# A change to a kernel

A Trainium2 kernel in raw Bass. Each change is traced through the code before it is run; then its result is given, and at the end why.

## The inputs

From the reference program:

~~~python
D_MODEL = 1024
BATCH = 1
SEQ = 256
DEPTH = 1
CHUNK = 64
Q_BLOCK = 128
EPS = 1e-6
D_ATTN = D_MODEL // 2
HEAD_DIM = 64
N_HEADS = D_ATTN // HEAD_DIM
N_IDX_HEADS = 4
IDX_DIM = 64
TOPK_MAX = 256
D_POOL = D_MODEL // 2
POOL_WINDOWS = (2, 4, 8, 16)
N_POOL_GROUPS = len(POOL_WINDOWS)
POOL_GROUP_DIM = D_POOL // N_POOL_GROUPS
N_BRANCH = 2
N_EXPERTS = 32
TOP_K_EXPERTS = 4
D_EXPERT = D_MODEL
SWIGLU_LIMIT = 7.0
SWIGLU_ALPHA = 1.702
_WIDTHS = (D_ATTN, D_ATTN, D_ATTN, N_IDX_HEADS * IDX_DIM, IDX_DIM, N_IDX_HEADS, D_POOL, N_BRANCH * D_MODEL)
D_IN_PROJ = sum(_WIDTHS)
SPLIT_OFFSETS = tuple(int(v) for v in np.cumsum(_WIDTHS)[:-1])
kernel_name = "hybrid_dsa_pool_moe_block"
_drawn_inputs = setup_inputs
def setup_inputs(seed: int = 0) -> dict:
    key = jax.random.key(seed)
    ks = jax.random.split(key, 20)
    f32 = jnp.float32
    nrm = lambda k, shape, s: jax.random.normal(k, shape, f32) * s
    return {
        "x": nrm(ks[0], (BATCH, SEQ, D_MODEL), 1.0),
        "attn_norm_g": 1.0 + nrm(ks[1], (DEPTH, D_MODEL), 0.05),
        "w_in": nrm(ks[2], (DEPTH, D_MODEL, D_IN_PROJ), D_MODEL ** -0.5),
        "q_norm_g": 1.0 + nrm(ks[3], (DEPTH, HEAD_DIM), 0.05),
        "k_norm_g": 1.0 + nrm(ks[4], (DEPTH, HEAD_DIM), 0.05),
        "pool_w": nrm(ks[5], (DEPTH, N_POOL_GROUPS, POOL_GROUP_DIM, POOL_GROUP_DIM), POOL_GROUP_DIM ** -0.5),
        "pool_b": nrm(ks[6], (DEPTH, D_POOL), 0.02),
        "pool_scale": 1.0 + nrm(ks[7], (DEPTH, D_POOL), 0.05),
        "w_branch_attn": nrm(ks[8], (DEPTH, D_ATTN, D_MODEL), D_ATTN ** -0.5),
        "w_branch_pool": nrm(ks[9], (DEPTH, D_POOL, D_MODEL), D_POOL ** -0.5),
        "w_out": nrm(ks[10], (DEPTH, D_MODEL, D_MODEL), D_MODEL ** -0.5),
        "ffn_norm_g": 1.0 + nrm(ks[11], (DEPTH, D_MODEL), 0.05),
        "router_w": nrm(ks[12], (DEPTH, D_MODEL, N_EXPERTS), D_MODEL ** -0.5),
        "router_b": nrm(ks[13], (DEPTH, N_EXPERTS), 0.01),
        "expert_w1": nrm(ks[14], (DEPTH, N_EXPERTS, D_MODEL, 2 * D_EXPERT), D_MODEL ** -0.5),
        "expert_b1": nrm(ks[15], (DEPTH, N_EXPERTS, 2 * D_EXPERT), 0.02),
        "expert_w2": nrm(ks[16], (DEPTH, N_EXPERTS, D_EXPERT, D_MODEL), D_EXPERT ** -0.5),
        "expert_b2": nrm(ks[17], (DEPTH, N_EXPERTS, D_MODEL), 0.02),
    }
def setup_inputs(seed=0):
    import zlib
    import numpy as np
    out = dict(_drawn_inputs(seed))
    spreads = {}
    factors = {'q_norm_g': 4.13, 'k_norm_g': 3.072, 'expert_b1': 5.503, 'expert_b2': 6.362}
    for name, (base, spread) in spreads.items():
        noise = np.random.default_rng([zlib.crc32(name.encode()), seed]).standard_normal(out[name].shape)
        drawn = base * np.exp(spread * noise) if base else spread * noise
        out[name] = __import__('jax').numpy.asarray(drawn.astype(out[name].dtype))
    for name, factor in factors.items():
        out[name] = (out[name] * factor).astype(out[name].dtype)
    return out
~~~

## The kernel

This version passes the check below. Parts that the changes do not touch are left out, as marked.

~~~python
from contextlib import ExitStack
import concourse.bass as bass
from concourse import mybir
F32 = mybir.dt.float32
I32 = mybir.dt.int32
ALU = mybir.AluOpType
ACT = mybir.ActivationFunctionType
AX_X = mybir.AxisListType.X
P = 128
BANK = 512
EPS = 1e-6
CHUNK = 64
TOPK_MAX = 256
POOL_WINDOWS = (2, 4, 8, 16)
SWIGLU_LIMIT = 7.0
SWIGLU_ALPHA = 1.702
TOP_EXPERTS = 4
NOT_SELECTED = -1.0e30
INADMISSIBLE = -1.0e38
TAKEN = -3.0e38
SLOTS = 64
FIRST_SLOTS = 64
def block_kernel(nc, x, attn_norm_g, w_in, q_norm_g, k_norm_g, pool_w, pool_b, pool_scale,
                 w_branch_attn, w_branch_pool, w_out, ffn_norm_g, router_w, router_b,
                 expert_w1, expert_b1, expert_w2, expert_b2, out):
    _, T, D = x.shape
    HD = q_norm_g.shape[1]
    DA = w_branch_attn.shape[1]
    H = DA // HD
    G = len(POOL_WINDOWS)
    E = router_w.shape[2]
    FE = expert_w2.shape[2]
    IH, ID = 4, 64
    TT = T // P
    KD = D // P
    KA = DA // P
    TOPK = min(TOPK_MAX, T // 4)
    KEYS = [P * (tt + 1) for tt in range(TT)]
    KEY_AT = [0, KEYS[0]]
    KEYS_ALL = sum(KEYS)
    COL_IQ = 3 * DA
    COL_IK = COL_IQ + IH * ID
    COL_IW = COL_IK + ID
    COL_U = COL_IW + IH
    COL_G = COL_U + DA
    W_IDX = COL_U - COL_IQ
    assert T == 2 * P and D == 1024 and DA == BANK and HD == 64 and FE == D and E == 32
    assert P % CHUNK == 0 and 2 * CHUNK == P and TOPK == CHUNK
    (B_IDX, B_K, B_Q, B_V, B_U, B_G0) = range(6)
    B_WA, B_WP, B_WO = B_G0 + 4, B_G0 + 5, B_G0 + 6
    N_BLOCKS = B_WO + 2
    POSITIONS = 6
    RING = 10
    EXTRA = RING
    CHUNK_N = 4096
    W1_ROWS, W2_ROWS = CHUNK_N // (2 * FE), CHUNK_N // D
    W1_CHUNKS, W2_CHUNKS = KD // W1_ROWS, KD // W2_ROWS
    CHUNKS = E * (W1_CHUNKS + W2_CHUNKS)
    SLOT_ORDER = (4, 5, 6, 7, 0, 1, 3, 2, 8, EXTRA, 9)
    BLOCK_PLACE = (9, 5, 6, 0, 1, 8)
# ... lines 61 to 67 stand in the diff
        def sem(name):
            return ctx.enter_context(nc.semaphore(name))
        ring = sb("ring", [P, RING, CHUNK_N])
        def scratch(slot, at, size):
            flat = ring[:, :, :].rearrange("p s n -> p (s n)")
            base = slot * CHUNK_N + at
            return flat[:, base:base + size]
        hT = scratch(HIDDEN, 0, KD * T).rearrange("p (k t) -> p k t", k=KD)
        hS = scratch(HIDDEN, KD * T, 2 * KD * P).rearrange("p (s k t) -> p s k t", s=4, k=KD // 2)
        wide_t = [scratch(SUMS, 2048 * i, 2048).rearrange("p (k n) -> p k n", k=KD // 2) for i in range(2)]
        branch_t = [[scratch(SUMS, 2048 * b + 1024 * i, 1024).rearrange("p (k n) -> p k n", k=KA // 2) for i in range(2)]
                    for b in range(2)]
        gates = scratch(GATES, 0, TT * 2 * D).rearrange("p (a n) -> p a n", a=TT)
        iqT = scratch(GATES, 0, 2 * T).rearrange("p (b t) -> p b t", b=2)
        ikT = scratch(GATES, 512, T)
        relu = scratch(GATES, 768, IH * KEYS_ALL).rearrange("p (h n) -> p h n", h=IH)
        score = scratch(GATES, 2304, KEYS_ALL)
        iwT = score[0:IH, 0:T]
        qT = scratch(GATES, CHUNK_N - KA * T, KA * T).rearrange("p (k t) -> p k t", k=KA)
        probs = [scratch(PROBS, H * KEY_AT[tt], H * KEYS[tt]).rearrange("p (h n) -> p h n", h=H) for tt in range(TT)]
        kT = scratch(PROBS, H * KEYS_ALL, KA * T).rearrange("p (k t) -> p k t", k=KA)
        probsT_early, probsT_late = scratch(PROBS, H * KEYS_ALL, 2 * BANK), scratch(PROBS, 0, 2 * BANK)
        xs = sb("xs", [P, TT, D])
        xn = sb("xn", [P, TT, D])
        work = sb("work", [P, 9, BANK])
        diffT, pooledT, v = (work[:, 1:3], work[:, 3:5], work[:, 5:7])
        squares = [work[:, i] for i in (1, 2, 5, 6)]
        diffT = diffT.rearrange("p a (b t) -> p (a b) t", b=2)
        pooledT = pooledT.rearrange("p a (b t) -> p (a b) t", b=2)
        kn, qn, u = (xn[:, i, :].rearrange("p (a n) -> p a n", a=TT) for i in (0, 1, 0))
        uT = xn[:, 1, :].rearrange("p (g t) -> p g t", g=G)
        sumT = xn[:, 0, :].rearrange("p (g t) -> p g t", g=G)
        attnT = xn[:, 0, :].rearrange("p (k t) -> p k t", k=KA)
        attnS = xn[:, 1, :].rearrange("p (s k t) -> p s k t", s=4, k=KA // 2)
        pooledS = work[:, 1:3, :].rearrange("p a n -> p (a n)").rearrange("p (s k t) -> p s k t", s=4, k=KA // 2)
        mergedT = xn[:, :, :].rearrange("p a (k t) -> p (a k) t", t=T)
        mergedS = work[:, 1:5, :].rearrange("p s (k t) -> p s k t", t=P)
        x1T = work[:, 1:5].rearrange("p a (b t) -> p a b t", b=4)
# ... lines 106 to 111 stand in the diff
        pick = sb("pick", [P, TT, SLOTS])
        put = sb("put", [P, TT, 2 * SLOTS])
        putT = sb("putT", [P, TT * P])
        bias_pick = sb("bias_pick", [P, SLOTS])
        mod_e = sb("mod_e", [P, E])
        b1_rows = sb("b1_rows", [P, BANK])
        ident = sb("ident", [P, P])
        ones = sb("ones", [P, P])
        before = sb("before", [P, P])
        slot_id = sb("slot_id", [P, 2 * SLOTS])
        b2_rows = sb("b2_rows", [P, BANK])
        kept1, kept2, kept5 = work[:, 0], work[:, 7], b2_rows[:, :]
        rw = sb("rw", [P, KD, E])
        rb = sb("rb", [P, E])
        unselected = work[:, 3, 0:KEYS_ALL]
        inv_row = put[:, :, :].rearrange("p a n -> p (a n)")
        gain_rows = pick[0:8, :, :].rearrange("p a n -> p (a n)")
        vec_rows = putT[0:10, 0:P]
        vecs = sb("vecs", [P, 34])
        V_G1, V_PB, V_PS, V_QK, V_G2, V_G2W = 0, 8, 12, 16, 18, 26
        pool_wsb = work[:, 8].rearrange("p (g d) -> p g d", g=G)
        inv_count = sb("inv_count", [P, G, 16])
        top8 = sb("top8", [P, TT, 8])
        stats = sb("stats", [P, 2, 4 * TT])
        head_ss = sb("head_ss", [P, 2 * TT, H])
        eps = sb("eps", [P, 1])
        neg_max = sb("neg_max", [P, TT, H])
        iw = sb("iw", [P, TT, IH])
        max_l = sb("max_l", [P, TT, H])
        den = sb("den", [P, TT, H])
        qk_gain = sb("qk_gain", [P, 1])
        logit = sb("logit", [P, TT, E])
        rt8 = sb("rt8", [P, TT, 8])
        rexp = sb("rexp", [P, TT, E])
        rsum = sb("rsum", [P, TT, 4])
        chosen = sb("chosen", [P, TT, E])
        weight = sb("weight", [P, TT, 4 * E])
        weightT = rw[:, :, :].rearrange("p k n -> p (k n)")
        place = sb("place", [P, TT, E])
        most = sb("most", [1, 8])
        most_i = sb("most_i", [1, 8], I32)
        bank = [ctx.enter_context(nc.psum_tensor(f"bank{i}", [P, BANK], F32)) for i in range(8)]
        acc = bank[0:4]
        ps_gate, ps_lin, ps_out, ps_gather = bank[4:8]
        first_ps = (ps_gather, bank[3])
        x_in = [sem(f"x_in{i}") for i in range(TT)]
        small_in = sem("small_in")
        block_in = [sem(f"block_in{i}") for i in range(POSITIONS)]
        b2_in = sem("b2_in")
        chunk_in = [sem(f"chunk_in{i}") for i in range(RING + 1)]
        HALVES, THIRDS = ((0, 2), (2, 4)), ((0, 2), (2, 3), (3, 4))
        TAIL = {(E - 2, 1): HALVES, (E - 1, 0): HALVES, (E - 1, 1): THIRDS}
        tail_parts = [(e, c, i) for (e, c), parts in TAIL.items() for i in range(len(parts))]
        part_in = [sem(f"part_in{i}") for i in range(len(tail_parts))]
        def tail_in(e, c, i):
            return part_in[tail_parts.index((e, c, i))]
        chunk_used, half_used = sem("chunk_used"), sem("half_used")
        first_gathered, first_hT = sem("first_gathered"), sem("first_hT")
        names = """gain_in idx_late consts inv_ok ident_ok vec_row_ok vec_ps vec_ok x_ss x_rms x_inv inv_diag inv_ps inv_row xT_ps hT_dve hT_act
            idx_ps ik_sb iw_ps idx_sb iw_sb kq_sq kq_ss kq_rms kq_norm dots_ps relu_ok scored mask_ok c21_ok kT_ps kT_sb qT_ps qT_sb logit_ps masked negmax prob_ok uT_ps uT_sb
            gate_sb prob_share probT_ps probT_sb attn_ps attnT_sb diff_ok
            token_sum weight_sum early_sum product_ps kept_sb
            c11_ok c12_ok c22_read c22_ok pooled_ps pooled_sb merge_ok mT_ps mT_sb out_read out_ps x1_ok x1_rms
            x1T_ps x1T_act x1T_dve rw_ok groups_ps groups_sb logits2_ps rt_top rt_exp rt_ok weight_ps weight_ok weightT_sb first_pick place_ps
            most_ok result_dve result_act stored bias_ok""".split()
        s = {n: sem(n) for n in names}
        dve_step, act_step, pool_step = sem("dve_step"), sem("act_step"), sem("pool_step")
        pick_ok, gathered, hTe_ok, gemm1, gate_ok, sig_ok, glu_ok = (
            sem(n) for n in "pick_ok gathered hTe_ok gemm1 gate_ok sig_ok glu_ok".split())
        put_ok, put_ps, put_sb, actT_ps, actT_sb, gemm2, out_ok, lin_ok, rows_ok, rowsT_ps = (
            sem(n) for n in "put_ok put_ps put_sb actT_ps actT_sb gemm2 out_ok lin_ok rows_ok rowsT_ps".split())
        acc_done = sem("acc_done")
        f_w, f_pick, f_ps, f_hT, f_g1, f_gate, f_sig, f_lin, f_half, f_glu, f_actT, f_actTs, f_g2, f_out, f_ids, f_rows, f_rowsT = (
            sem("f_" + n) for n in "w pick ps hT g1 gate sig lin half glu actT actTs g2 out ids rows rowsT".split())
        block = ctx.enter_context(nc.Block())
        class Chain:
# ... lines 188 to 214 left out
            return probs[tt][:, h, :]
        def probT(j):
            return (probsT_late if j in (2, 3) else probsT_early)[:, j % 2 * BANK:(j % 2 + 1) * BANK]
        def quarters(w, rows, cols):
            return [w[:, r * rows:(r + 1) * rows, c * cols:(c + 1) * cols] for r in range(2) for c in range(2)]
        (KQ, VU, GA, GP, WA, WP, WO) = range(7)
        PIECES = 6
        PIECE_BANKS = ((0, 1, 7), (2, 3, 6), (2, 3, 4), (5, 4, 3), (2, 6, 7), (5, 3, 4), (0, 1, 2))
        def piece_weights(p):
            if p < WA or p == WO:
                pair = ((B_K, B_Q), (B_V, B_U), (B_G0, B_G0 + 1), (B_G0 + 2, B_G0 + 3), (), (), (B_WO, B_WO + 1))[p]
                lo, hi = (block_w(i, BANK) for i in pair)
                return lo[:, 0:KD // 2, :], hi[:, 0:KD // 2, :], lo[:, KD // 2:KD, :], hi[:, KD // 2:KD, :]
            return quarters(block_w(B_WA + p - WA, D, KA), KA // 2, BANK)
        def piece_tokens(p):
            a11, a21, a12, a22 = quarters(hT if p < WA else (attnT, pooledT, mergedT)[p - WA], (KA if p in (WA, WP) else KD) // 2, P)
            return a11, a12, a21, a22
        def piece_sums(p):
            if p == WO:
                return [mergedS[:, i] for i in (0, 1, 3, 2)], wide_t
            a, t = (hS, wide_t) if p < WA else ((attnS, pooledS)[p - WA], branch_t[p - WA])
            return [a[:, i] for i in range(4)], t
        PRODUCTS = [(p, n) for p in (KQ, VU) for n in (1, 2, 5, 6, 3, 7, 4)] + [
            (GA, n) for n in (5, 1, 2, 6, 3, 7, 4)] + [(GP, n) for n in (1, 5, 2, 6, 3, 7, 4)] + [
            (WA, n) for n in (1, 5, 2, 6, 3, 7)] + [(WP, 1), (WA, 4)] + [(WP, n) for n in (5, 2, 6, 3, 7, 4)] + [
            (WO, n) for n in (1, 2, 5, 6, 3, 7)]
        WEIGHT_SUMS = ((KQ, 1), (KQ, 2), (KQ, 3), (KQ, 4), (GA, 1), (GA, 2), (GA, 3), (GP, 1), (GA, 4), (GP, 2), (GP, 3), (WA, 1), (WA, 2),
                       (GP, 4), (WP, 1), (WP, 2), (WA, 3), (WP, 3), (WA, 4), (WO, 1), (WP, 4), (WO, 2), (WO, 3), (WO, 4))
        EARLY_SUMS = ((VU, 1), (VU, 2), (VU, 3), (VU, 4))
        KEPT = [(p, n) for p in range(PIECES) for n in ((5, 1, 6) if p == GA else (1, 5, 6))]
        LAST_BANK = {KQ: 7, VU: 3}
        def product_made(p, n):
            return s["product_ps"], PRODUCTS.index((p, n)) + 1
        def weight_summed(p, i):
            if (p, i) in EARLY_SUMS:
                return s["early_sum"], EARLY_SUMS.index((p, i)) + 1
            return s["weight_sum"], WEIGHT_SUMS.index((p, i)) + 1
        def weight_terms(p, i):
            b11, b12, b21, b22 = piece_weights(p)
            t1, t2 = piece_sums(p)[1]
            return ((t1, b12, b11), (t2, b22, t1), (b12, b22, b12), (b21, b21, t2))[i - 1]
        def kept(p, n):
            return s["kept_sb"], KEPT.index((p, n)) + 1
        def gate_cols(p, half):
            return slice((p - GA) * D + half * BANK, (p - GA) * D + (half + 1) * BANK)
        PROB_JOBS = [[(0, 4 * j + i, 0) for i in range(4)] for j in range(2)] + [
            [(1, 2 * j + i // 2, i % 2) for i in range(4)] for j in range(4)]
        PROB_AT = {u: BANK * j + P * i for j, job in enumerate(PROB_JOBS) for i, u in enumerate(job)}
        def w1_chunk(e, c):
            return c if e == 0 else W1_CHUNKS + (e - 1) * (W1_CHUNKS + W2_CHUNKS) + c
        def w2_chunk(e, c):
            at = (e + 1) * (W1_CHUNKS + W2_CHUNKS) - W2_CHUNKS
            return at + c if e == E - 1 else at + W1_CHUNKS + c
        W1_LAST = [w1_chunk(e, W1_CHUNKS - 1) for e in range(E)]
        W2_LAST = [w2_chunk(e, W2_CHUNKS - 1) for e in range(E)]
        TURN = 5
        W1_WIDE, W2_WIDE = TURN + 1, TURN
        PAIRED = range(w1_chunk(W1_WIDE, 0), w1_chunk(E - 1, 0))
        APART = [w2_chunk(e, 0) // 2 for e in range(2 * TURN - 1, E - 2, TURN)]
        SLOT, LANDED, LANDED_AT, counts = [], [], [], [0] * (RING + 1)
        for n in range(CHUNKS):
            if n in PAIRED:
                two = PAIRS[(n - PAIRED.start) // 2 % len(PAIRS)]
                at = n % 2 if n // 2 in APART else 0
                SLOT.append(two[n % 2])
                LANDED_AT.append(two[at])
                counts[two[at]] += 16 if at == n % 2 else 0
            else:
                SLOT.append(SLOT_ORDER[n % (RING + 1)] if n <= EXTRA_LAST + RING else SLOT[n - RING])
                LANDED_AT.append(SLOT[n])
                counts[SLOT[n]] += 32 if n in HALVED else 16
            LANDED.append(counts[LANDED_AT[n]])
        def before_it(n):
            return n - RING - 1 if n <= EXTRA_LAST + RING else n - RING
        def ring_halves(slot):
            return [ring[:, slot, h * CHUNK_N // 2:(h + 1) * CHUNK_N // 2] for h in range(2)]
# ... lines 291 to 299 stand in the diff
        def pair_slot(n):
            assert n in PAIRED and n // 2 not in APART and SLOT[n] + 1 == SLOT[n + 1]
            return ring[:, SLOT[n]:SLOT[n] + 2, :].rearrange("p s n -> p (s n)")
        TURN_CHUNKS = TURN * (W1_CHUNKS + W2_CHUNKS)
        assert TURN_CHUNKS % RING == 0 and (E - 2) % TURN == 0
        def chunk_at(i, n):
            return chunk_halves(n), (chunk_in[LANDED_AT[n]], i * (LANDED[n + TURN_CHUNKS] - LANDED[n]) + LANDED[n])
        def w1_dram(e, c):
            rows = W1_ROWS * P
            return expert_w1[0][bass.ds(e, 1), c * rows:(c + 1) * rows, :].rearrange("a (p k) n -> p (a k n)", p=P)
        def w2_dram(e, c):
            rows = W2_ROWS * P
            return expert_w2[0][bass.ds(e, 1), c * rows:(c + 1) * rows, :].rearrange("a (p k) n -> p (a k n)", p=P)
        def w1_wide(e, b):
            rows = 2 * W1_ROWS * P
            return expert_w1[0][bass.ds(e, 1), b * rows:(b + 1) * rows, :].rearrange("a (p k) n -> p (a k n)", p=P)
        def w2_wide(e):
            return expert_w2[0][bass.ds(e, 1), :, :].rearrange("a (p k) n -> p (a k n)", p=P)
        def every(ap, step, j):
            at = j // step * step * P
            return ap[:, at:at + step * P].rearrange("p (n k) -> p k n", k=step)[:, j % step, :]
        def pairs(ap, h):
            return ap[:, :].rearrange("p (n k) -> p n k", k=KD)[:, :, KD // 2 * h:KD // 2 * (h + 1)]
        PASSES = -(-(T - FIRST_SLOTS) // SLOTS)
        PASS_DMAS = W1_CHUNKS + W2_CHUNKS
        def gather(pe, tt):
            for half in range(2):
                mm = pe.matmul(ps_gather[SLOTS * half:SLOTS * (half + 1), :], pick[:, tt, :],
                               xs[:, tt, half * BANK:(half + 1) * BANK], start=(tt == 0), stop=(tt == TT - 1))
            return mm
        def gather_first(pe, tt, half, blocks=range(4)):
            for j in blocks:
                mm = pe.matmul(first_ps[half][:, j * SLOTS:(j + 1) * SLOTS], every(xs[:, tt, :], W1_ROWS, 4 * half + j), pick[:, tt, :],
                               start=(tt == 0 and j == 0), stop=(tt == TT - 1), skip_group_check=True)
            return mm
        def transpose_rows(pe, step=W1_ROWS):
            for j in range(4):
                mm = pe.transpose(ps_gather[:, j * P:(j + 1) * P], every(rows_e, step, j), ident[:, :])
            return mm
        def transpose_put(pe, dst=ps_out):
            for tt in range(TT):
                mm = pe.transpose(dst[:, tt * P:(tt + 1) * P], put[:, tt, :], ident[:, :])
            return mm
        def up_bias(pe, first=True):
            for q in range(4):
                dst = (ps_gate, ps_lin)[q // 2][SLOTS * (q % 2):SLOTS * (q % 2 + 1), :]
                rows = slice(E * q, E * (q + 1))
                mm = pe.matmul(dst, bias_pick[rows, :], b1_rows[rows, :], start=first, stop=not first, skip_group_check=True)
            return mm
        def up(pe, w, c, rows=range(W1_ROWS), bias_first=True):
            for a in rows:
                k = c * W1_ROWS + a
                at = (k % 4) * P + (k // 4) * SLOTS
                for q in range(4):
                    dst = (ps_gate, ps_lin)[q // 2][SLOTS * (q % 2):SLOTS * (q % 2 + 1), :]
                    col = q * BANK
                    mm = pe.matmul(dst, hTe[:, at:at + SLOTS], w[a][:, col:col + BANK],
                                   start=(k == 0 and not bias_first), stop=(k == KD - 1 and bias_first), skip_group_check=True)
            return mm
        def transpose_act(pe, blocks=range(4), dst=ps_gate):
            for j in blocks:
                mm = pe.transpose(dst[:, j * P:(j + 1) * P], every(act_e, W2_ROWS, j), ident[:, :])
            return mm
        def transpose_act_wide(pe, blocks=range(4), dst=ps_gate, src=act_e):
            for j in blocks:
                mm = pe.transpose(dst[:, j * P:(j + 1) * P], src[:, j * P:(j + 1) * P], ident[:, :])
            return mm
        def copy_act_wide(dst, src, blocks=slice(0, 4)):
            for h in range(2):
                for i in range(2):
                    last = nc.scalar.copy(dst[halves(h), :].rearrange("p (j i s) -> p i j s", i=2, s=SLOTS)[:, i, blocks, :],
                                          src[halves(i), :].rearrange("p (j h s) -> p h j s", h=2, s=SLOTS)[:, h, blocks, :])
            return last
        def down(pe, w, c, rows=range(W2_ROWS), ps=ps_out, actT=actT_e, wide=False):
            for a in rows:
                k = c * W2_ROWS + a
                at = k * SLOTS if wide else (k % 4) * P + (k // 4) * SLOTS
                for half in range(2):
                    col = a % 2 * D + half * BANK
                    mm = pe.matmul(ps[SLOTS * half:SLOTS * (half + 1), :], actT[:, at:at + SLOTS],
                                   w[a // 2][:, col:col + BANK], start=(k == 0), stop=(k == KD - 1))
            return mm
        def scatter(pe, done=None, tiles=range(TT), at=putT, src=out_e):
            for tt in tiles:
                for half in range(2):
                    rows = halves(half)
                    mm = pe.matmul(acc[2 * tt + half][:, :], at[rows, tt * P:(tt + 1) * P], src[rows, :],
                                   start=False, stop=True, skip_group_check=True)
                    if done is not None:
                        mm.then_inc(done, 1)
            return mm
        def inv_x1(tt):
            return stats[:, 1, 2 * tt + 1:2 * tt + 2]
        def build_pick(ids, e):
            for tt in range(TT):
                last = nc.vector.tensor_scalar(pick[:, tt, :], ids[:, 0:SLOTS], place[:, tt, bass.ds(e, 1)], inv_x1(tt),
                                               ALU.is_equal, ALU.mult)
            return last
        def build_put(ids, e):
            for tt in range(TT):
                last = nc.vector.tensor_scalar(put[:, tt, :], ids[:, :], place[:, tt, bass.ds(e, 1)],
                                               weight[:, tt, bass.ds(e, 1)], ALU.is_equal, ALU.mult)
            return last
        def build_bias_pick(e):
            return nc.vector.tensor_copy(bias_pick[:, :], mod_e[:, bass.ds(e, 1)].to_broadcast([P, SLOTS]))
        def rowsT_out(at=V_G2):
            gain = vecs[:, at:at + KD].rearrange("p (h j a) -> p j h a", h=2, a=1).to_broadcast([P, 4, 2, SLOTS])
            return nc.vector.tensor_tensor(hTe.rearrange("p (j h n) -> p j h n", j=4, h=2),
                                           ps_gather[:, :].rearrange("p (j h n) -> p j h n", j=4, h=2), gain, ALU.mult)
        def halves(parity):
            return slice(SLOTS * parity, SLOTS * (parity + 1))
        @block.sync
        def _(sp):
            for tt in range(TT):
                sp.dma_start(xs[:, tt, :], x[0, tt * P:(tt + 1) * P, :]).then_inc(x_in[tt], 16)
            def used(i):
                done, n = {B_IDX: (s["idx_ps"], 2), B_K: product_made(KQ, 4), B_Q: product_made(KQ, 4), B_V: product_made(VU, 4),
                           B_U: product_made(VU, 4), B_G0: product_made(GA, 4), B_G0 + 1: product_made(GA, 4),
                           B_G0 + 2: product_made(GP, 4), B_G0 + 3: product_made(GP, 4), B_WA: product_made(WA, 4),
                           B_WP: product_made(WP, 4)}[i]
                sp.wait_ge(done, n)
            def load_block(i):
                if i == B_IDX:
                    dst, src = block_w(i, W_IDX), w_in[0][:, COL_IQ:COL_U]
                elif i < B_WA:
                    col = {B_K: DA, B_Q: 0, B_V: 2 * DA, B_U: COL_U}.get(i, COL_G + (i - B_G0) * BANK)
                    dst, src = block_w(i, BANK), w_in[0][:, col:col + BANK]
                elif i == B_WA:
                    dst, src = block_w(i, D, KA), w_branch_attn[0]
                elif i == B_WP:
                    dst, src = block_w(i, D, KA), w_branch_pool[0]
                else:
                    half = i - B_WO
                    dst, src = block_w(i, BANK), w_out[0][:, half * BANK:(half + 1) * BANK]
                if i >= POSITIONS:
                    used(i - POSITIONS)
                src = src.rearrange("(k p) n -> p k n", p=P)
                if i == B_IDX:
                    sp.dma_start(dst[:, 0:KD // 2, :], src[:, 0:KD // 2, :]).then_inc(block_in[i % POSITIONS], 16)
                    sp.dma_start(dst[:, KD // 2:KD, :], src[:, KD // 2:KD, :]).then_inc(s["idx_late"], 16)
                else:
                    sp.dma_start(dst, src).then_inc(block_in[i % POSITIONS], 16)
            def load_w1(e, c):
                n = w1_chunk(e, c)
                sp.dma_start(chunk_slot(n), w1_dram(e, c)).then_inc(chunk_in[SLOT[n]], 16)
            def load_w2(e, c):
                n = w2_chunk(e, c)
                sp.dma_start(chunk_slot(n), w2_dram(e, c)).then_inc(chunk_in[SLOT[n]], 16)
            def load_half(n, src, half):
                sp.dma_start(chunk_halves(n)[half], src[:, half * CHUNK_N // 2:(half + 1) * CHUNK_N // 2]).then_inc(chunk_in[SLOT[n]], 16)
            for i in range(N_BLOCKS):
                load_block(i)
# ... lines 452 to 461 stand in the diff
            load_half(w2_chunk(0, 1), w2_dram(0, 1), 0)
            load_w1(1, 2)
            sp.wait_ge(*product_made(WO, 1))
            load_half(w2_chunk(0, 0), w2_dram(0, 0), 0)
            sp.wait_ge(*product_made(WO, 6))
            sp.wait_ge(*weight_summed(WO, 4))
            load_w1(1, 3)
            sp.wait_ge(*product_made(WO, 3))
            load_half(w1_chunk(2, 0), w1_dram(2, 0), 1)
            sp.wait_ge(*product_made(WO, 7))
            load_half(w1_chunk(2, 0), w1_dram(2, 0), 0)
# ... lines 473 to 478 stand in the diff
                e, c = (n - W1_CHUNKS) // (W1_CHUNKS + W2_CHUNKS), (n - W1_CHUNKS) % (W1_CHUNKS + W2_CHUNKS)
                return (True, e + 1, c) if c < W1_CHUNKS else (False, e, c - W1_CHUNKS)
            def wait_used(n):
                is_w1, e, c = chunk_of(n)
                if c == (W1_CHUNKS if is_w1 else W2_CHUNKS) - 1:
                    sp.wait_ge(gemm1 if is_w1 else gemm2, e + 1)
                else:
                    sp.wait_ge(chunk_used, (4 * e - 1 if is_w1 and e else 4 * e + (0 if is_w1 else 6)) + c + 1)
            def load_early(n):
                is_w1, e, c = chunk_of(n)
                src = w1_dram(e, c) if is_w1 else w2_dram(e, c)
                if n in HALVED:
                    sp.wait_ge(half_used, before_it(n) + 1)
                    sp.dma_start(chunk_halves(n)[0], src[:, 0:CHUNK_N // 2]).then_inc(chunk_in[SLOT[n]], 16)
                    wait_used(before_it(n))
                    sp.dma_start(chunk_halves(n)[1], src[:, CHUNK_N // 2:CHUNK_N]).then_inc(chunk_in[SLOT[n]], 16)
# ... lines 495 to 500 stand in the diff
                sp.dma_start(chunk_slot(n), src[:, half * CHUNK_N:(half + 1) * CHUNK_N]).then_inc(chunk_in[LANDED_AT[n]], 16)
            def load_step(i, j):
                e = i * TURN + j
                sp.wait_ge(gemm1, e)
                load_pair(w1_chunk(j + 1, 0), w1_wide(e + 1, 0))
                sp.wait_ge(gemm2, e - 1)
                load_pair(w1_chunk(j + 1, 2), w1_wide(e + 1, 1))
                n, src = w2_chunk(j, 0), w2_wide(e)
                if n // 2 in APART:
                    for c in range(W2_CHUNKS):
                        sp.wait_ge(chunk_used, e * 4 + c)
                        load_last(n + c, src, c)
# ... lines 513 to 519 stand in the diff
                    load_step(i, TURN + j)
            def load_last_w1(e, c):
                load_last(w1_chunk(e, c), w1_wide(e, c // 2), c % 2)
            def load_tail(e, c):
                src = w2_wide(e)[:, c * CHUNK_N:(c + 1) * CHUNK_N]
                for i, (a, b) in enumerate(TAIL[e, c]):
                    sp.dma_start(chunk_slot(w2_chunk(e, c))[:, a * D:b * D], src[:, a * D:b * D]).then_inc(tail_in(e, c, i), 16)
            e = E - 2
            sp.wait_ge(chunk_used, e * 4 - 2)
            load_last_w1(e + 1, 0)
            sp.wait_ge(gemm1, e)
            load_last_w1(e + 1, 1)
            sp.wait_ge(chunk_used, e * 4 - 1)
            load_last_w1(e + 1, 2)
            sp.wait_ge(gemm2, e - 1)
            load_last_w1(e + 1, 3)
            sp.wait_ge(chunk_used, e * 4)
            load_last(w2_chunk(e, 0), w2_wide(e), 0)
            sp.wait_ge(chunk_used, e * 4 + 1)
            load_tail(e, 1)
            sp.wait_ge(chunk_used, e * 4 + 2)
            load_tail(e + 1, 0)
            sp.wait_ge(gemm1, e + 1)
            load_tail(e + 1, 1)
            sp.wait_ge(s["most_ok"], 1)
            most_reg = sp.value_load(most_i[0:1, 0:1], min_val=0, max_val=T)
            with sp.If(most_reg > FIRST_SLOTS):
                with sp.Fori(0, PASSES) as r:
                    with sp.Fori(0, E) as e:
                        sp.wait_ge(acc_done, (r * E + e) * (2 * TT) + 2 * TT)
                        for c in range(W1_CHUNKS):
                            sp.dma_start(ring[:, c, :], w1_dram(e, c)).then_inc(f_w, 16)
                        for c in range(W2_CHUNKS):
                            sp.dma_start(ring[:, W1_CHUNKS + c, :], w2_dram(e, c)).then_inc(f_w, 16)
            for tt in range(TT):
                cols = slice(tt * BANK, (tt + 1) * BANK)
                sp.wait_ge(s["result_dve"], tt + 1)
                sp.dma_start(out[0, tt * P:(tt + 1) * P, cols], xs[:, tt, cols]).then_inc(s["stored"], 16)
            sp.wait_ge(s["stored"], 16 * 2 * TT)
        @block.gpsimd
        def _(pool):
            chain = Chain(pool, pool_step)
            chain.link(nc.gpsimd.memset(ident[:, :], 0.0))
            nc.gpsimd.affine_select(out=ident[:, :], in_=ident[:, :], compare_op=ALU.not_equal, fill=1.0,
                                    base=0, pattern=[[-1, P]], channel_multiplier=1).then_inc(s["ident_ok"], 1)
            chain.link(nc.gpsimd.memset(ones[:, :], 1.0))
            nc.gpsimd.affine_select(out=before[:, :], in_=ones[:, :], compare_op=ALU.is_gt, fill=0.0,
                                    base=0, pattern=[[1, P]], channel_multiplier=-1).then_inc(s["consts"], 1)
            nc.gpsimd.iota(slot_id[:, :], [[0, 2], [1, SLOTS]], base=1, channel_multiplier=0,
                           allow_small_or_imprecise_dtypes=True).then_inc(s["consts"], 1)
            chain.link(nc.gpsimd.iota(inv_count[:, :, :], [[0, G], [1, 16]], base=1, channel_multiplier=0,
                                      allow_small_or_imprecise_dtypes=True))
            for g, w in enumerate(POOL_WINDOWS):
                nc.gpsimd.tensor_scalar_min(inv_count[:, g, :], inv_count[:, g, :], float(w)).then_inc(s["consts"], 1)
            def early_sum(p, i):
                before_this = EARLY_SUMS.index((p, i))
                if before_this:
                    pool.wait_ge(s["early_sum"], before_this)
                out, x, y = weight_terms(p, i)
                nc.gpsimd.tensor_tensor(out, x, y, ALU.subtract).then_inc(s["early_sum"], 1)
            pool.wait_ge(*block_landed(B_V))
            pool.wait_ge(*block_landed(B_U))
            pool.wait_ge(*weight_summed(KQ, 4))
            pool.wait_ge(*product_made(KQ, 5))
            pool.wait_ge(s["scored"], 1)
            early_sum(VU, 1)
            pool.wait_ge(*product_made(KQ, 6))
            pool.wait_ge(s["scored"], 2)
            early_sum(VU, 2)
            early_sum(VU, 3)
            pool.wait_ge(*product_made(VU, 2))
            early_sum(VU, 4)
            pool.wait_ge(s["uT_sb"], 2)
            pool.wait_ge(s["inv_ok"], 1)
            src = uT
            for j in range(G):
                dst = (sumT, diffT)[j % 2]
# ... lines 597 to 606 left out
        def _(act):
# ... lines 608 to 774 left out
            for b in range(2):
                act.wait_ge(s["x1T_ps"], b + 1)
                nc.scalar.copy(x1T[:, b, :, :], bank[4 + b][:, :].rearrange("p (k t) -> p k t", k=4)).then_inc(s["x1T_act"], 1)
# ... lines 778 to 784 left out
            nc.scalar.copy(x1T[:, 3, :, :], bank[4][:, :].rearrange("p (k t) -> p k t", k=4)).then_inc(s["x1T_act"], 1)
# ... lines 786 to 824 left out
            for e in range(TURN):
                expert(e, e + 1 >= W2_WIDE)
            with act.Fori(0, (E - 2) // TURN - 1) as i:
                for j in range(TURN):
                    expert(i * TURN + TURN + j, True)
# ... lines 830 to 862 left out
        def _(dve):
# ... lines 864 to 1107 left out
            def choose(tt):
# ... lines 1109 to 1111 left out
                dve.wait_ge(s["logits2_ps"], tt + 1)
# ... lines 1113 to 1150 left out
            nc.vector.tensor_copy(x1T[:, 2, 0:2, :], bank[5][:, 0:BANK // 2].rearrange("p (k t) -> p k t", k=2)).then_inc(s["x1T_dve"], 1)
# ... lines 1152 to 1154 left out
            nc.vector.tensor_copy(x1T[:, 2, 2:4, :], bank[1][:, 0:BANK // 2].rearrange("p (k t) -> p k t", k=2)).then_inc(s["x1T_dve"], 1)
# ... lines 1156 to 1220 left out
            for e in range(TURN):
                expert(e, e >= W2_WIDE, V_G2, e == 0)
            with dve.Fori(0, (E - 2) // TURN - 1) as i:
                for j in range(TURN):
                    expert(i * TURN + TURN + j, True, V_G2W)
# ... lines 1226 to 1259 left out
        def _(pe):
# ... lines 1261 to 1515 left out
            def route_by_groups():
                for k in range(KD):
                    c = k % 4
                    mm = pe.matmul(bank[7][E * c:E * (c + 1), 0:P], rw[:, k, :], x1T[:, k // 4, c, :], start=(k < 4), stop=(k >= 4),
                                   skip_group_check=True, tile_position=(0, E * c))
                mm.then_inc(s["groups_ps"], 1)
            def add_groups():
                pe.wait_ge(s["groups_sb"], 1)
                pe.matmul(bank[7][:, 2 * P:2 * P + E], weight[:, 0, :], mod_e[:, :], start=True, stop=True).then_inc(s["logits2_ps"], 1)
            def route(blocks):
                for k in blocks:
                    mm = pe.matmul(bank[2][:, 0:E], x1T[:, 2 + k // 4, k % 4, :], rw[:, k, :], start=(k == KD // 2), stop=(k == KD // 2 - 1))
                if k == KD // 2 - 1:
                    mm.then_inc(s["logits2_ps"], 1)
# ... lines 1530 to 1613 left out
            def up_early(w, c):
                up(pe, w, c, range(0, 1)).then_inc(half_used, 1)
                return up(pe, w, c, range(1, W1_ROWS))
            def down_early(w, c):
                down(pe, w, c, range(0, W2_ROWS // 2)).then_inc(half_used, 1)
# ... lines 1619 to 1623 left out
            def up_first():
                pe.wait_ge(first_hT, 1)
                for c in range(W1_CHUNKS):
                    w, landed = chunk_at(0, w1_chunk(0, c))
# ... lines 1628 to 1634 left out
            def up_expert(i, j, up_chunk, first=False):
                e = i * TURN + j
# ... lines 1637 to 1641 left out
                for c in range(W1_CHUNKS):
                    w, landed = chunk_at(i, w1_chunk(j, c))
# ... lines 1644 to 1648 left out
            def up_last():
# ... lines 1650 to 1653 left out
                for c in range(W1_CHUNKS):
                    w, landed = chunk_halves(w1_chunk(E - 1, c)), chunk_landed(w1_chunk(E - 1, c))
# ... lines 1656 to 1658 left out
            def down_expert(i, j, down_chunk):
                e = i * TURN + j
# ... lines 1661 to 1669 left out
            def down_tail(e, c, ps, actT):
                for i, (a, b) in enumerate(TAIL[e, c]):
                    pe.wait_ge(tail_in(e, c, i), 16)
                    mm = down(pe, chunk_halves(w2_chunk(e, c)), c, range(a, b), ps, actT, True)
# ... lines 1674 to 1698 left out
            def step(i, j, up_chunk, down_chunk, act_wide, rows_wide, first=False):
                e = i * TURN + j
# ... lines 1701 to 1714 left out
            for j in range(TURN):
# ... lines 1716 to 1718 left out
            with pe.Fori(0, (E - 2) // TURN - 1) as i:
                for j in range(TURN):
                    step(i, TURN + j, up_whole, down_wide, True, True)
# ... lines 1722 to 1726 left out
            pe.wait_ge(*chunk_landed(w2_chunk(E - 2, 0)))
            down(pe, chunk_halves(w2_chunk(E - 2, 0)), 0, wide=True)
# ... lines 1729 to 1743 left out
            with pe.If(most_reg > FIRST_SLOTS):
                with pe.Fori(0, PASSES * E) as n:
# ... lines 1746 to 1755 left out
                    for c in range(W1_CHUNKS):
                        mm = up(pe, ring_halves(c), c)
# ... lines 1758 to 1761 left out
                    for c in range(W2_CHUNKS):
                        mm = down(pe, ring_halves(W1_CHUNKS + c), c)
# ... lines 1764 to 1770 left out
def kernel(**inputs):
# ... lines 1772 to 1777 left out
    for name in _INS:
        a = _np.ascontiguousarray(inputs[name])
        arrays[f"in_{name}_dram"] = a
        args.append(nc.dram_tensor(f"in_{name}_dram", a.shape, _mybir.dt.from_np(a.dtype), kind="ExternalInput").ap())
    for i, (shape, dtype) in enumerate(_OUTS):
        dt = _mybir.dt.from_np(_np.dtype(dtype))
        args.append(nc.dram_tensor(f"out_{i}_dram", shape, dt, kind="ExternalOutput").ap())
# ... lines 1785 to 1787 left out
~~~

## The check

Each version is built for the chip and then run in the instruction-level simulator with its race detector on. The run must end, and the outputs must be finite and agree with the reference within bounds. A version can fail by a data race, a semaphore race, a deadlock, NaN or inf, wrong values, a read of memory that it has not written, or a refusal by the build. The simulator fills memory that was never written with NaN and refuses most reads of bytes that still belong to an earlier tile.

## Change 1, to the kernel above

~~~diff
--- before.py
+++ after.py
@@ -61,7 +61,8 @@
     SUMS, GATES, PROBS, HIDDEN = 2, 3, 4, 7
     PAIRS = ((6, 7), (0, 1), (2, 3), (8, 9), (4, 5))
     EXTRA_LAST = 20
-    HALVED = (8, 9, 10, 11, 12, 15, 16, 20)
+    HALVED = (2, 8, 9, 10, 11, 12, 13, 15, 16, 20)
+    LATE = 2
     with ExitStack() as ctx:
         def sb(name, shape, dt=F32):
             return ctx.enter_context(nc.sbuf_tensor(name, shape, dt))
@@ -106,6 +107,7 @@
         hTe, gate_e, sig_e, lin_e, actT_e = (work[:, i] for i in range(5))
         rows_e, out_e, act_e = hTe, lin_e, gate_e
         extra_slot = (work[:, 5:9, :].rearrange("p a n -> p (a n)"), xn[:, :, :].rearrange("p a n -> p (a n)"))
+        late_half = x1T.rearrange("p a b t -> p (a b t)")
         putT_last, actT_last, out_last = work[:, 5, 0:TT * P], work[:, 6], work[:, 7]
         act_last = work[:, 8]
         g2_rows = work[0:KD // W1_ROWS, 4, 0:W1_ROWS * P]
@@ -291,9 +293,15 @@
         def chunk_halves(n):
             if SLOT[n] == EXTRA:
                 return extra_slot
+            if n == LATE:
+                return ring_halves(SLOT[LATE])[0], late_half
+            if RING < n <= RING + 1 + LATE:
+                freed = [ring_halves(SLOT[LATE])[1]] + [half for m in range(LATE) for half in ring_halves(SLOT[m])]
+                freed.append(ring_halves(SLOT[LATE])[0])
+                return freed[2 * (n - RING - 1):2 * (n - RING)]
             return ring_halves(SLOT[n])
         def chunk_slot(n):
-            assert SLOT[n] != EXTRA
+            assert SLOT[n] != EXTRA and n != LATE and not RING < n <= RING + 1 + LATE
             return ring[:, SLOT[n], :]
         def chunk_landed(n):
             return chunk_in[LANDED_AT[n]], LANDED[n]
@@ -452,10 +460,13 @@
             sp.wait_ge(s["attn_ps"], TT)
             load_w1(0, 0)
             used(B_G0 + 3)
-            for c in (1, 2, 3):
-                load_w1(0, c)
+            load_w1(0, 1)
+            load_half(w1_chunk(0, LATE), w1_dram(0, LATE), 0)
+            load_w1(0, 3)
             used(B_WA)
             load_w1(1, 0)
+            sp.wait_ge(*chunk_landed(0))
+            load_half(RING + 1, w1_dram(2, 1), 0)
             used(B_WP)
             load_w1(1, 1)
             sp.wait_ge(s["mT_ps"], 2 * TT)
@@ -473,6 +484,8 @@
             sp.wait_ge(s["out_ps"], 2)
             load_half(w2_chunk(0, 0), w2_dram(0, 0), 1)
             load_half(w2_chunk(0, 1), w2_dram(0, 1), 1)
+            sp.wait_ge(s["logits2_ps"], TT)
+            load_half(w1_chunk(0, LATE), w1_dram(0, LATE), 1)
             def chunk_of(n):
                 if n < W1_CHUNKS:
                     return True, 0, n
@@ -495,6 +508,15 @@
                 else:
                     wait_used(before_it(n))
                     sp.dma_start(chunk_slot(n), src).then_inc(chunk_in[SLOT[n]], 16)
+            def load_shifted():
+                for n in range(RING + 1, RING + 2 + LATE):
+                    src = w1_dram(2, n - w1_chunk(2, 0))
+                    if n > RING + 1:
+                        wait_used(n - RING - 2)
+                        sp.wait_ge(*chunk_landed(n - RING - 1))
+                        sp.dma_start(chunk_halves(n)[0], src[:, 0:CHUNK_N // 2]).then_inc(chunk_in[SLOT[n]], 16)
+                    sp.wait_ge(half_used, n - RING)
+                    sp.dma_start(chunk_halves(n)[1], src[:, CHUNK_N // 2:CHUNK_N]).then_inc(chunk_in[SLOT[n]], 16)
             def load_pair(n, src):
                 sp.dma_start(pair_slot(n), src).then_inc(chunk_in[LANDED_AT[n]], 16)
             def load_last(n, src, half):
@@ -513,7 +535,8 @@
                 else:
                     sp.wait_ge(chunk_used, e * 4 + 1)
                     load_pair(n, src)
-            for n in range(w1_chunk(2, 1), w1_chunk(TURN + 1, 0)):
+            load_shifted()
+            for n in range(RING + 2 + LATE, w1_chunk(TURN + 1, 0)):
                 load_early(n)
             with sp.Fori(0, (E - 2) // TURN - 1) as i:
                 for j in range(TURN):
~~~

### Trace

1. The hunks in order.
- Hunk 1: `HALVED` gains chunks 2 and 13, and `LATE = 2`. This touches `counts` and `LANDED`.
- Hunk 2: `late_half` is a flat view of `x1T`, that is `work[:, 1:5]`, 2048 floats.
- Hunk 3: `chunk_halves` is remapped for n = 2 and n = 11, 12, 13, and `chunk_slot` refuses those n.
- Hunk 4: chunk 2 loads only its first half early. The first half of chunk 11 loads after `chunk_landed(0)`.
- Hunk 5: the second half of chunk 2 loads into `late_half` after `logits2_ps >= TT`.
- Hunk 6: `load_shifted` loads chunks 11 to 13.
- Hunk 7: `load_shifted()` is called and the `load_early` loop starts at 14.

2. Numbers. `W1_ROWS` = 2, `W1_CHUNKS` = 4, `W2_ROWS` = 4, `W2_CHUNKS` = 2.
- Expert 0 w1 is chunks 0 to 3, expert 1 w1 is 4 to 7, expert 0 w2 is 8 and 9, expert 2 w1 is 10 to 13, expert 1 w2 is 14 and 15.
- `SLOT` for 0 to 10 is 4, 5, 6, 7, 0, 1, 3, 2, 8, EXTRA, 9. Chunks 11, 12, 13 map to slots 4, 5, 6.
- `PAIRED` starts at `w1_chunk(6, 0)` = 34.

3. The new map. `freed` = [slot 6 high, slot 4 low, slot 4 high, slot 5 low, slot 5 high, slot 6 low].
- Chunk 11 is (6 high, 4 low), chunk 12 is (4 high, 5 low), chunk 13 is (5 high, 6 low).
- Chunk 2 is (6 low, `late_half`). Each half is 2048 floats, as `up` needs for four column blocks of 512.
- `w1_dram(2, 1)` is chunk 11, so the source in hunk 4 matches.
- The slices of a list work as `w[a]`. `chunk_slot` is not called on 2 or 11 to 13 in the printed lines.

4. Do the semaphore counts agree with the DMAs?
- Slot 4: chunk 0 gives 16, then chunk 11 gives two halves, so `LANDED[11]` = 48. One half comes from hunk 4 and one from `load_shifted`.
- Slot 5: 16, then 48, both halves from `load_shifted`.
- Slot 6: chunk 2 gives 32 (hunks 4 and 5) and chunk 13 gives 32 more, so 64.
- All counts match.

5. Can a wait on `chunk_in` be met by the wrong DMA? The Trainium skill, "DMA: Bandwidth & Descriptors", warns that two DMAs in flight on one semaphore can fill each other's count.
- The first half of chunk 11 follows `sp.wait_ge(*chunk_landed(0))`. Chunks 12 and 13 follow `chunk_landed(1)` and `chunk_landed(2)`. Each earlier total is therefore passed alone before a new increment is issued.
- PE's own wait for `chunk_in[4] >= 16` may run after the early half of chunk 11 is issued. The value 16 was by then already reached by chunk 0 alone, so the wait still means chunk 0 has landed.

6. Is slot 6 high free for chunk 11's early half?
- It is written after `used(B_G0 + 3)`, the same wait under which the old full load of chunk 2 wrote all of slot 6. Block 8 sits at `BLOCK_PLACE[2]` = 6 and is released by `product_made(GP, 4)`.
- Chunk 2's low half touches other bytes, so this closes.

7. `load_shifted` by hand.
- n = 11: it waits `half_used >= 1` (row 0 of chunk 0, slot 4 low), then writes slot 4 low.
- n = 12: `wait_used(0)` is `chunk_used >= 1`, which frees slot 4 high. `half_used >= 2` frees slot 5 low.
- n = 13: `wait_used(1)` is `chunk_used >= 2`, which frees slot 5 high. `half_used >= 3` frees slot 6 low.
- The old code waited `half_used >= before_it(n) + 1`, which numbers the increments by chunk up to 10. The value 3 therefore belongs to chunk 2.
- Chunk 14 goes to slot 7 after `gemm1 >= 1`, unchanged.

8. Next owners of slots 4, 5, 6 are chunks 22, 23, 24.
- Chunk 22 waits `before_it` = 11, though slot 4 now also holds half of chunk 12. Chunk 21 is loaded first and waits `before_it(21)` = 10, then 22 waits `wait_used(11)`: e = 2, c = 1, `chunk_used >= 7 + 1 + 1 = 9`.
- That count marks chunk 11 consumed. Chunk 22 is not in `HALVED`, so it writes all of `ring[:, 4, :]`, including slot 4 high, which is row 0 of chunk 12.
- PE reads chunk 12 only after chunk 11, in `up_expert`, and signals it with `chunk_used` 10.

9. Does any other SP wait cover that read?
- Before chunk 22, SP waited at most: `gemm2 >= 1` for chunk 20 (`wait_used(9)`), `chunk_used >= 8` for chunk 21, and `chunk_used >= 9` for chunk 22.
- A check on the numbering: expert 0 up gives 1 to 3, expert 1 up gives 4 to 6 (4e − 1 = 3), expert 0 down gives 7 (0 + 6 + 0 + 1), expert 2 up gives 8 to 10. The value 9 is the end of chunk 11, and nothing later is waited.
- `EXTRA_LAST + RING` = 30, so `before_it(22)` = 22 − 11 = 11 and `SLOT[22]` = `SLOT_ORDER[0]` = 4, as used above.
- The DMA of chunk 22 thus writes slot 4 high while PE's matmuls on row 0 of chunk 12 are unordered with it. This holds on every schedule.
- Chunk 23 repeats the fault: `wait_used(12)` is 10, and slot 5 high is row 0 of chunk 13. Chunk 24 waits `gemm1 >= 3` and is covered.

10. Does `late_half` meet an earlier fault?
- The DMA writes `work[:, 1:5]` after `logits2_ps >= 2`. `add_groups` and `route` give one increment each, and `route` is the last printed reader of `x1T`.
- `add_groups` follows `groups_sb`, which should follow `route_by_groups`. The `x1T` writers and `mergedS` reads precede these through waits in omitted lines.
- `work[:, 1:5]` is also `gate_e`, `sig_e`, `lin_e` and `actT_e`, whose first writes need expert 0's up to be finished, which is after chunk 2 is read. `hTe` is `work[:, 0]` and is outside the range.
- The waits of those writers, and the users of `g2_rows`, are left out.

11. Is there a deadlock? SP waits `logits2_ps >= 2` before the late half, and PE needs that half only in `up_first`, after routing. `chunk_landed(0)` depends only on a DMA already issued. The waits of `load_shifted` depend on chunks 0 to 2, all issued earlier, so no cycle forms.

12. Weighing. Counts, semaphore sharing and the shifted loads close on printed waits. The `late_half` write is the earliest risky access and appears covered by `logits2_ps >= TT`. The reuse of slots 4 and 5 by chunks 22 and 23 was not adjusted to the shift: each overwrites a half that the next chunk still has to be read from, with a wait one count short. The forecast is a data race between the DMA of chunk 22 and PE's read of row 0 of chunk 12.

Verdict before the run: it fails with a data race (chance of passing: 7 in 100).

### Result

The version failed with a data race.

~~~text
RaceCondition: Single-core race (core 0)
WRITE(ring) without proper synchronization with prior op READ(ring) which is PE instruction #548, but this WRITE is only synchronized with PE instructions through #545. The current op is SDMA packets on HWDGE queue of SP (qSPDynamicHW) engines 0,1,2,3,4,5,6,7,8,9,10,11,12,13,14,15 (#48 on engine 0).
Prior Instruction I-2570 :  PE Matmult out=[dt.float32@bank5_set:[[512, 64], [1, 512]]] in=[dt.float32@ring_set+19456:[[40960, 128], [1, 512]], dt.float32@work_set+64:[[4608, 128], [1, 64]]] start_tensor_calc=False stop_tensor_calc=False tile_size=(128, 64) tile_position=(0, 0) 
Current Instruction I-139 :  SP DMACopy wait:S[chunk_used]>=9 out=[dt.float32@ring_set+16384:[[40960, 128], [1, 4096]]] in=[dt.float32@in_expert_w1_dram_set+8388608:[[4096, 128], [1, 4096]]] queue=qSPDynamicHW mode=Copy oob_is_err=True cce_op=AluOpType.bypass single_packet=False ant_dge_precooked=True  update:S[chunk_in4]+=16
~~~

## Trying a fix

Steps 8 and 9 found it: I-139, chunk 22, writes `ring` from 16384 after `chunk_used` 9, while I-2570 reads 19456, chunk 12's row 0. Chunks 22 and 23 must wait for chunks 12 and 13; `load_early` issues both, so its whole-slot wait moves one chunk on.

~~~diff
--- before.py
+++ after.py
@@ -507,5 +507,6 @@
                     sp.dma_start(chunk_halves(n)[1], src[:, CHUNK_N // 2:CHUNK_N]).then_inc(chunk_in[SLOT[n]], 16)
                 else:
-                    wait_used(before_it(n))
+                    last_user = before_it(n)
+                    wait_used(last_user + 1 if RING < last_user <= RING + LATE else last_user)
                     sp.dma_start(chunk_slot(n), src).then_inc(chunk_in[SLOT[n]], 16)
             def load_shifted():
~~~

Chunk 22 now waits for `chunk_used` 10, the end of chunk 12, and chunk 23 for `gemm1` 3, the end of chunk 13. Chunk 24 already waits for `gemm1` 3, and other chunks keep their waits. Chunks 10 to 13 are issued earlier, so no cycle appears, and no increment changes. A later conflict hidden by this stop is the remaining risk, but the slots after chunk 24 are used as before, so a pass is likely. Chance of passing: 88 in 100.

The patched version passed the check.

The pass confirms that waiting one chunk further clears the reported overwrite; it does not separate the wait of chunk 22 from that of chunk 23, and the patched version was not run on a chip. The patch cures the fault and keeps the shifted halves. It orders slightly more than the bytes need: each load also waits for row 1 of the next chunk, although only that chunk's row 0 lies in the slot. The PE lines that raise `chunk_used` and `gemm1` are left out, so the counts 10 and `gemm1` 3 rest on the numbering in `wait_used`.

## Why change 1 failed

The rule comes from the code's own slot map: a load that overwrites a whole slot must wait for the last reader of each half. Before the change slot 4 held chunk 11 alone and slot 5 held chunk 12 alone, so the chunk that `before_it` names was also the last reader.

A chip is exposed too (not run): nothing orders the DMA behind those matmuls, so expert 4's weights can replace expert 2's.

The trace in hindsight. Steps 8 and 9 decided it, and both hold: the half that chunk 12 keeps in slot 4 outlives the wait that chunk 22 inherited.

The repeat that step 9 names for chunk 23 is not in the message. The patched version moves that wait as well, so the run does not test it alone.

Step 6 rested on the left-out `block_w`, step 7 on the `half_used` numbering inferred from the old waits, and steps 10 and 11 on left-out waits around `late_half` and `up_first`. The patched version keeps those lines and passes, which settles these doubts for the simulator only.

To carry over. When a change shifts ring chunks so that one slot holds halves of two chunks, follow each such slot to its next load. Check that the load's wait covers the last reader of both halves, not only the chunk that `before_it` names.
